# A change to a kernel

A Trainium2 kernel in raw Bass. Each change is traced through the code before it is run; then its result is given, and at the end why.

## The inputs

From the reference program:

~~~python
D_MODEL = 1024
BATCH = 1
SEQ = 1024
DEPTH = 1
DEC_BATCH = 8
DEC_SEQ = 1
PAST_LEN = 8192
PAGE_SIZE = 128
CONV_WIDTH = 3
CONV_A_WIDTH = D_MODEL // 2
SSM_WIDTH = D_MODEL // 2
SSM_GROUP = 16
SSM_GROUPS = SSM_WIDTH // SSM_GROUP
SSM_STATE = 64
D_FF = 2816
PLE_DIM = 256
NORM_EPS = 1e-6
DT_MIN = 1e-3
DT_MAX = 1e-1
IN_PROJ_WIDTH = 3 * CONV_A_WIDTH + SSM_WIDTH + 2 * D_MODEL
SPLITS = (CONV_A_WIDTH, 2 * CONV_A_WIDTH, 3 * CONV_A_WIDTH,
          3 * CONV_A_WIDTH + SSM_WIDTH, 3 * CONV_A_WIDTH + SSM_WIDTH + D_MODEL)
kernel_name = "hybrid_shortconv_s5_convffn_step"
~~~

The reference program's inputs, by name, type and shape:

~~~text
x_prompt: float32 [1, 1024, 1024]
x_sample: float32 [8, 1, 1024]
p_prompt: float32 [1, 1, 1024, 256]
p_sample: float32 [1, 8, 1, 256]
state_conv_a: float32 [1, 8, 2, 512]
state_ssm_re: float32 [1, 8, 32, 64]
state_ssm_im: float32 [1, 8, 32, 64]
state_ffn_conv: float32 [1, 8, 2, 2816]
norm_mix: float32 [1, 1024]
w_in: float32 [1, 1024, 4096]
conv_a_w: float32 [1, 3, 512]
conv_a_b: float32 [1, 512]
w_out_a: float32 [1, 512, 1024]
log_dt: float32 [1, 32]
lam_re: float32 [1, 32, 64]
lam_im: float32 [1, 32, 64]
b_re: float32 [1, 32, 64, 16]
b_im: float32 [1, 32, 64, 16]
c_re: float32 [1, 32, 16, 64]
c_im: float32 [1, 32, 16, 64]
d_skip: float32 [1, 512]
w_glu_a: float32 [1, 512, 1024]
w_glu_b: float32 [1, 512, 1024]
w_o: float32 [1, 1024, 1024]
norm_ffn: float32 [1, 1024]
w_up: float32 [1, 1024, 5632]
ffn_conv_w: float32 [1, 3, 2816]
ffn_conv_b: float32 [1, 2816]
w_down: float32 [1, 2816, 1024]
norm_ple: float32 [1, 1024]
w_ple_gate: float32 [1, 1024, 1024]
w_ple: float32 [1, 256, 1024]
norm_final: float32 [1024]
~~~

## The kernel

This version passes the check below. Parts that the changes do not touch are left out, as marked.

~~~python
import math
from contextlib import ExitStack
import concourse.bass as bass
from concourse import mybir
F32 = mybir.dt.float32
F32R = mybir.dt.float32r
I32 = mybir.dt.int32
ALU = mybir.AluOpType
ACT = mybir.ActivationFunctionType
P = 128
D = 1024
SEQ = 1024
NB = 8
T = SEQ + NB
NCH = 3
TN = T // NCH
DT = D // P
CA = D // 2
CT = CA // P
FF = 2816
FT = FF // P
FP = FT // 2
# ... lines 23 to 27 left out
G = 32
NJ = G // 2
HG = 16
NS = 64
CH = 8
NC = SEQ // CH
NBLK = NC // CH
UC = NC + NB
UW = NC + 2 * NB
SW = 2 * NB + NC
# ... lines 38 to 46 left out
NPOW = A_BLOCK(3, 1) + 1
# ... lines 48 to 50 left out
N_U, N_P2, G_P2 = 0, 4, 4
N_P3, G_P3 = 16, 16
N_P4, G_P4 = 32, 32
N_P5, G_P5 = 56, 48
N_A0, G_A0 = 64, 56
N_P6, G_P6 = 65, 57
N_END, G_END = N_P6 + 12 * (FP - 1), G_P6 + 4 * (FP - 1)
N_DOWN_END = N_END + 3
N_P7, G_P7 = N_DOWN_END + DT, G_END + 3
# ... lines 60 to 71 left out
def M_YO(q):
    return M_IN(CT) + 4 * q
# ... lines 74 to 85 left out
        self.eng, self.sem, self.n, self.i, self.per = eng, sem, 0, None, 0
    def link(self, ins):
        ins.then_inc(self.sem, 1)
        self.n += 1
        self.eng.wait_ge(self.sem, self.n if self.i is None else self.i * self.per + self.n)
# ... lines 91 to 96 left out
def decoder_step(nc, a, out):
    ctx = ExitStack()
    with ctx:
        def sem(name):
            return ctx.enter_context(nc.semaphore(name))
# ... lines 102 to 106 left out
        D0 = C0 + 8 * TB4
        E0 = D0 + 8 * TB4
        def at(name, shape, off, dt=F32):
            return nc.alloc_sbuf_tensor_at(name, shape, dt, offset=off)
        XH = at("XH", [P, DT * T], A0, F32R)
        XL = at("XL", [P, DT * T], A0 + 8 * TB4, F32R)
# ... lines 113 to 127 left out
        GH = at("GH", [P, 2 * T], B0, F32R)
        GL = at("GL", [P, 2 * T], B0 + 2 * TB4, F32R)
# ... lines 130 to 135 left out
        LDT = at("LDT", [NJ, 2], tiny0 + 1024)
        DTM = at("DTM", [NJ, 2], tiny0 + 1056)
        E1 = at("E1", [NJ, P], tiny0 + 1088)
        E2 = at("E2", [NJ, P], tiny0 + 1600)
        E3 = at("E3", [NJ, P], tiny0 + 2112)
        EI = at("EI", [NJ, P], tiny0 + 2624, I32)
        KF = at("KF", [NJ, 2, P], tiny0 + 3136)
        CS = at("CS", [NJ, 2, P], tiny0 + 4160)
        Q1 = at("Q1", [NJ, 4, P], tiny0 + 5184)
# ... lines 145 to 150 left out
        DHW = at("DHW", [P, 2 * D], C0, F32R)
        DLW = at("DLW", [P, 2 * D], C0 + 8192, F32R)
# ... lines 153 to 158 left out
        W2 = at("W2", [P, 2, NJ, (CH + 1) * HG], D0)
        S = at("S", [P, NJ, 2, SW], D0)
        SC = [at(f"SC{q}", [P, CH, UC], D0 + 32 * SW * q) for q in range(CT)]
        UU = [at(f"U{b}", [P, CH, UW], (D0 + 18560, C0 + 16384)[b // 2] + 4 * CH * UW * (b % 2)) for b in range(4)]
# ... lines 163 to 169 stand in the diff
        RS = at("RS", [P, T], E0)
        W0 = E0 + TB4
        WST = at("WST", [P, 2, D], W0)
        WH = at("WH", [P, 2 * D], W0 + 8192, F32R)
        WL = at("WL", [P, 2 * D], W0 + 16384, F32R)
        T0 = W0 + 24576
        TA = at("TA", [P, T], T0)
        TBf = at("TB", [P, T], T0 + TB4)
        TC = at("TC", [P, T], T0 + 2 * TB4)
# ... lines 179 to 183 left out
        k0 = T0 + 3 * TB4
# ... lines 185 to 187 left out
        CB = at("CB", [P, CT + FT, 2 * NB], k0 + 1024 + 544)
        LAST = at("LAST", [P, CT + FT, NB + 2], k0 + 1568 + 1664)
        FS = at("FS", [P, 2, NJ, NB + 1], k0 + 3232 + 1056)
        S0 = at("S0", [P, 2, NJ, NB], k0 + 4288 + 1152)
# ... lines 192 to 197 stand in the diff
        PS = ctx.enter_context(nc.psum_tensor("PS", [P, 8, 512], F32))
        xscr = nc.dram_tensor("xscr", [DT, P, T], F32, kind="Internal").ap()
        uscr = nc.dram_tensor("uscr", [CA, T], F32, kind="Internal").ap()
        yscr = nc.dram_tensor("yscr", [G, P, UC], F32, kind="Internal").ap()
# ... lines 202 to 204 left out
        s_lam = sem("s_lam")
# ... lines 206 to 211 left out
        s_md = sem("s_md")
        s_mf = sem("s_mf")
        s_stage = [sem("s_stage0"), sem("s_stage1")]
        s_wh = sem("s_wh")
        s_wl = sem("s_wl")
        s_po = sem("s_po")
        s_ev = sem("s_ev")
# ... lines 219 to 228 left out
        s_xl = sem("s_xl")
        s_nm = sem("s_nm")
        s_rt = sem("s_rt")
        s_dv = sem("s_dv")
# ... lines 233 to 244 left out
        s_us = [sem(f"s_us{q}") for q in range(CT)]
        s_ul = [sem(f"s_ul{q}") for q in range(CT)]
        s_uz = sem("s_uz")
        s_scan = sem("s_scan")
        s_w2s = sem("s_w2s")
# ... lines 250 to 256 stand in the diff
        s_va = sem("s_va")
        s_vh = sem("s_vh")
# ... lines 259 to 270 left out
        s_ge = sem("s_ge")
        s_g = sem("s_g")
        s_gh = sem("s_gh")
        s_gl = sem("s_gl")
        s_pc = sem("s_pc")
# ... lines 276 to 292 left out
        def bank(k):
            return PS[:, 6 + k % 2, :]
# ... lines 295 to 299 left out
        def tile(t, m):
            return t[:, bass.ts(m, T)]
        def power_rows(eng, link, o, v, js, n, tmp, sign, between=()):
# ... lines 303 to 321 left out
        def _(sp):
            win = a["w_in"][0].rearrange("(k p) n -> p k n", p=P)
            wup = a["w_up"][0].rearrange("(k p) n -> p k n", p=P)
# ... lines 325 to 331 left out
            def load(slot, src, tiles=DT, off=0):
                dst = WST[:, slot, off * P:(off + tiles) * P].rearrange("p (k n) -> p k n", n=P)
                sp.dma_start(dst, src).then_inc(s_stage[slot], 16)
            def tiles_of(w, col):
                return w[:, :, bass.ts(col, P)]
# ... lines 337 to 357 left out
            for q in (2, 3):
                sp.wait_ge(s_wl, q - 1)
# ... lines 360 to 368 left out
            def conv_group(g):
                q, part = divmod(g - G_P2, 3)
                sp.wait_ge(s_wl, g - 1)
                load(g % 2, tiles_of(win, (IN_H, IN_C, IN_B)[part] + q))
            def load_u(q, U):
                src = uscr[q * P:(q + 1) * P, :].rearrange("(g h) t -> h g t", h=HG)
                for r in range(CH):
                    i = CH - 1 - r
                    sp.dma_start(U[r * HG:(r + 1) * HG, :, NB:NB + NC], src[:, :, i * NC:(i + 1) * NC]).then_inc(s_ul[q], 16)
                sp.dma_start(U[0:HG, :, 0:NB], src[:, :, SEQ:T]).then_inc(s_ul[q], 16)
                sp.dma_start(U[P - HG:P, :, NB + NC:UW], src[:, :, SEQ:T]).then_inc(s_ul[q], 16)
            def states_turn(q):
                sp.wait_ge(s_scan, q + 1)
                sp.dma_start(sscr[q], S[:, 4 * q:4 * q + 4, :, 0:UC]).then_inc(s_sst, 16)
                sp.wait_ge(s_sst, 16 * (q + 1))
                for c in range(2):
                    for two in range(2):
                        rows = SC[q][c * NS:(c + 1) * NS, :, :].rearrange("n (j two) u -> n two j u", two=2)[:, two]
                        sp.dma_start(rows, sscr[q, two * NS:(two + 1) * NS, :, c, :]).then_inc(s_sc[q], 16)
# ... lines 388 to 393 left out
            conv_group(G_P2 + 2)
            sp.wait_ge(s_uz, 2)
            for q in (2, 3):
                sp.wait_ge(s_us[q], 32)
# ... lines 398 to 406 stand in the diff
            for r in range(CH):
                i = CH - 1 - r
# ... lines 409 to 450 stand in the diff
                load(0, tiles_of(win, m + IN_GS))
                sp.wait_ge(s_wl, m * 2 + G_P4)
                load(1, tiles_of(wgb, m), CT)
                load(1, tiles_of(wga, m), CT, CT)
            with sp.Fori(0, 4) as i:
                for j in range(2):
                    sp.wait_ge(s_wl, i * 2 + (G_P5 + j - 1))
                    load(j, tiles_of(wo, i * 2 + j))
                for j in range(2):
                    if j == 0:
                        sp.wait_ge(s_tl, DT + 1)
                    sp.wait_ge(s_ev, i * 2 + (N_P5 + j - 1))
# ... lines 463 to 480 stand in the diff
                sp.wait_ge(s_wl, G_P7 + m - 1)
                load((G_P7 + m) % 2, tiles_of(wgt, m))
# ... lines 483 to 485 left out
            with sp.Fori(0, 3) as i:
                for j in range(2):
                    sp.wait_ge(s_wl, i * 2 + (G_P7L + j - 1))
# ... lines 489 to 500 left out
            sp.wait_ge(s_po, N_P8)
            sp.dma_start(GF[:, :], a["norm_final"].rearrange("(o n) -> o n", o=1).to_broadcast([P, D])).then_inc(s_gf, 16)
            for t in range(DT + 1):
                sp.wait_ge(s_ev, N_P8 + t + 1)
# ... lines 505 to 512 left out
        def _(pool):
# ... lines 514 to 581 left out
            pool.wait_ge(s_ev, N_DOWN_END)
# ... lines 583 to 590 left out
        def _(act):
            own = _Steps(act, s_ac)
            copy = lambda o, i, f=ACT.Copy, **k: nc.scalar.activation(o, i, f, **k)
            def hi(g, slot, n_first, tiles=DT, i=None, per_trip=0):
                act.wait_ge(s_stage[slot], _stage_count(g, i, per_trip))
                if n_first is not None:
                    act.wait_ge(s_po, n_first)
                copy(WH[:, slot * D:slot * D + tiles * P], WST[:, slot, 0:tiles * P]).then_inc(s_wh, 1)
            def evict_misc(k, o, i, **kw):
                act.wait_ge(s_md, k + 1)
                copy(o, i, **kw).then_inc(s_mf, 1)
            def split_hi(count, xt, m, gain, sq, sums):
                if not isinstance(sums, int):
                    act.wait_ge(s_acc, sums)
                copy(tile(XH, m), xt, scale=gain).then_inc(s_xh, 1)
                if isinstance(sums, int):
                    act.wait_ge(s_acc, sums)
                copy(sq[:, :], xt, ACT.Square).then_inc(s_sq, 1)
            def rms(count, n):
                act.wait_ge(s_nm, count)
                copy(v3(RS[:, :]), set3(n + 1), ACT.Sqrt, bias=EP[:, :], scale=1.0 / D).then_inc(s_rt, 1)
# ... lines 612 to 617 left out
            def x_evict(t):
                w = P if t < DT else NB
                act.wait_ge(s_xt, 2 * t + 1)
                copy(X3[:, 0:4, t * P:t * P + w], bank(0)[:, :].rearrange("p (m t) -> p m t", t=P)[:, :, 0:w]).then_inc(s_xe[0], 1)
            def split_x(c):
                for r in range(2):
                    act.wait_ge(s_xe[r], 3 * (c + 1))
# ... lines 625 to 632 stand in the diff
            def roots(c):
                act.wait_ge(s_xq, 3 * c + 3)
                copy(SSQ[:, 1, 3 * c:3 * c + 3], SSQ[:, 0, 3 * c:3 * c + 3], ACT.Sqrt,
                     bias=EP[:, :], scale=1.0 / D).then_inc(s_xs, 1)
            def rs_evict(c):
                evict_misc(M_RS[c], RS[:, UCOL[c]:UCOL[c + 1]], bank(M_RS[c])[:, 0:UCOL[c + 1] - UCOL[c]])
            def store_u(q):
                act.wait_ge(s_ev, N_U + q + 1)
# ... lines 641 to 648 left out
            x_evict(2)
            evict_misc(M_VEC, KV[:, :], bank(M_VEC)[:, 0:NK1 + NK2])
# ... lines 651 to 661 stand in the diff
            for c in range(2):
                act.wait_ge(s_md, M_CT + c + 1)
                both = bank(M_CT + c)[:, :].rearrange("p (j two h) -> p two j h", two=2, h=HG)
                for two in range(2):
                    rows = slice(two * NS, two * NS + NS)
                    last = copy(CTT[rows, c, :, :], both[rows, two], scale=(1.0, -1.0)[c])
# ... lines 668 to 674 stand in the diff
                rs_evict(c)
            hi(3, 1, N_U + 2)
            evict_misc(M_CB, CB[:, :, :], bank(M_CB)[:, 0:(CT + FT) * 16].rearrange("p (t n) -> p t n", n=16))
            evict_misc(M_S0, S0[:, :, :, :], bank(M_S0)[:, 0:256].rearrange("p (c j b) -> p c j b", c=2, b=NB))
            act.wait_ge(s_ang, 1)
            copy(CS[:, :, :], KF[:, :, :], ACT.Sin).then_inc(s_sin, 1)
# ... lines 681 to 691 left out
            act.wait_ge(s_xl1, NCH * DT)
# ... lines 693 to 701 left out
            def evict_states(q):
                for j in range(4):
                    k = M_IN(q) + j
                    evict_misc(k, S[:, 4 * q + j, :, NB:SW], bank(k)[:, 0:2 * UC].rearrange("p (c n) -> p c n", n=UC))
# ... lines 706 to 717 stand in the diff
                     bias=KV[:, K_CAB + q:K_CAB + q + 1]).then_inc(s_cb, 1)
            def va_hi(q):
# ... lines 720 to 724 left out
                copy(tile(VA, VA_HI[q]), TA[:, :]).then_inc(s_vh, 1)
# ... lines 726 to 746 left out
            evict_y(0)
            tap(3)
            hi(G_P3 + 1, 1, N_P3, CT)
# ... lines 750 to 764 stand in the diff
                     TA[:, 0:SEQ].rearrange("p (i k b) -> p i k b", i=CH, k=CH),
# ... lines 766 to 773 stand in the diff
                for j in range(2):
                    n, g = N_P4 + 3 * j, G_P4 + 2 * j
                    hi(g + 1, 1, i * 6 + n, DT, i, 4)
                    hi(g + 2, 0, i * 6 + (n + 1), DT, i, 4)
                    act.wait_ge(s_ev, i * 6 + (n + 1))
                    copy(TA[:, :], TA[:, :], ACT.Sigmoid).then_inc(s_sg, 1)
                    act.wait_ge(s_po, i * 6 + (n + 2))
                    act.wait_ge(s_tf, i * 2 + (j + 1))
                    copy(v3(TBf[:, :]), set3(n + 1), ACT.Sigmoid).then_inc(s_ev, 1)
                    act.wait_ge(s_tf, i * 2 + (j + 2))
                    copy(tile(TH, i * 2 + j), TA[:, :]).then_inc(s_th, 1)
            with act.Fori(0, 4) as i:
                for j in range(2):
                    m = i * 2 + j
                    hi(G_P5 + j + 1, (j + 1) % 2, i * 2 + (N_P5 + j), DT, i, 2)
                    act.wait_ge(s_ev, i * 2 + (N_P5 + j + 1))
# ... lines 790 to 792 left out
            def hi_down(p, n_before):
                act.wait_ge(s_dst, p * 16 + 16)
                act.wait_ge(s_po, n_before)
                copy(DHW[:, :], DST[:, :, :].rearrange("p f n -> p (f n)")).then_inc(s_dh, 1)
# ... lines 797 to 800 left out
            def gelu(f):
                act.wait_ge(s_fc, f + 1)
                copy(TBf[:, :], TBf[:, :], ACT.Gelu_apprx_tanh).then_inc(s_ge, 1)
            def split_g(f, j):
                act.wait_ge(s_g, f + 1)
                copy(tile(GH, j), TC[:, :]).then_inc(s_gh, 1)
# ... lines 807 to 822 left out
            def p_hi(k):
                act.wait_ge(s_md, M_PT + k + 1)
                if k < 4:
                    kk, h = divmod(k, 2)
                    copy(PH[:, kk * T + 512 * h:kk * T + 512 * (h + 1)], bank(M_PT + k)[:, :]).then_inc(s_ph, 1)
                else:
                    copy(PH[:, :].rearrange("p (k t) -> p k t", t=T)[:, :, SEQ:T],
                         bank(M_PT + k)[:, 0:2 * NB].rearrange("p (k t) -> p k t", t=NB)).then_inc(s_ph, 1)
            split_g(FT - 2, 0)
            hi(G_END + 2, 1, N_END + 1)
            hi_down(FP - 1, N_END)
            p_hi(0)
# ... lines 835 to 848 stand in the diff
                split_hi(None, tile(XT, m), m, KV[:, K_PLE + m:K_PLE + m + 1], TC, DT + m + 1)
            def states_out(k):
                if k < 7:
                    w = 512 if k < 6 else 256
                    evict_misc(M_OUT + k, OST[:, 512 * k:512 * k + w], bank(M_OUT + k)[0:NB + 2, 0:w])
                else:
                    evict_misc(M_OUT + k, SST[:, 512 * (k - 7):512 * (k - 6)], bank(M_OUT + k)[0:NB + 1, :])
# ... lines 856 to 866 stand in the diff
            for m in range(2, DT):
# ... lines 868 to 871 left out
            for t in range(DT + 1):
                w = P if t < DT else NB
                act.wait_ge(s_po, N_P8 + t + 1)
                if t >= 4:
                    act.wait_ge(s_ev, N_P8 + t - 3)
                ssq, root = (TSC[0:w, k + t % 4:k + t % 4 + 1] for k in (0, 4))
                own.link(copy(TC[0:w, 0:D], out_banks(t).rearrange("p a b -> p (a b)"), ACT.Square, accum_out=ssq))
                copy(root, ssq, ACT.Sqrt, bias=EP[0:w, :], scale=1.0 / D).then_inc(s_ss, 1)
        @block.vector
        def _(dve):
# ... lines 882 to 885 left out
            def exp_small(o, x, e1, e2, ei):
                link(ts_(x, x, -87.0, 88.0, ALU.max, ALU.min))
                link(ts_(e1, x, 1.0 / math.log(2.0), MAGIC, ALU.mult, ALU.add))
                link(ts_(e1, e1, MAGIC, None, ALU.subtract))
                link(stt(x, e1, -0.693359375, x, ALU.mult, ALU.add))
                link(stt(x, e1, 2.12194440e-4, x, ALU.mult, ALU.add))
                link(ts_(e2, x, 1.0 / 5040, None, ALU.mult))
                for d in (720, 120, 24, 6, 2, 1):
                    link(stt(e2, e2, 1.0 / d, x, ALU.add, ALU.mult))
                link(ts_(e1, e1, 127.0, 8388608.0, ALU.add, ALU.mult))
                link(nc.vector.tensor_copy(ei, e1))
                link(stt(o, e2, 1.0, ei.bitcast(F32), ALU.add, ALU.mult))
            X3 = XT[:, :].rearrange("p (m t) -> p m t", t=T)
            def x_evict(t):
                w = P if t < DT else NB
                dve.wait_ge(s_xt, 2 * t + 2)
                nc.vector.tensor_copy(X3[:, 4:8, t * P:t * P + w],
                                      bank(1)[:, :].rearrange("p (m t) -> p m t", t=P)[:, :, 0:w]).then_inc(s_xe[1], 1)
            def split_x(c):
                for r in range(2):
                    dve.wait_ge(s_xe[r], 3 * (c + 1))
                for m in range(DT):
                    u = slice(UCOL[c], UCOL[c + 1])
                    dve.wait_ge(s_xh1, DT * c + m + 1)
                    stt(tile(XL, m)[:, u], tile(XT, m)[:, u], KV[:, K_MIX + m:K_MIX + m + 1], tile(XH, m)[:, u].bitcast(F32),
                        ALU.mult, ALU.subtract).then_inc(s_xl1, 1)
# ... lines 912 to 914 left out
                nc.vector.reciprocal(r, r).then_inc(s_rs, 1)
# ... lines 916 to 926 stand in the diff
            dtb = DTM[:, :].unsqueeze(2).to_broadcast([NJ, 2, NS])
# ... lines 928 to 942 left out
            ts_(KF[:, :, :], KF[:, :, :], -3.1415925, 3.1415925, ALU.max, ALU.min).then_inc(s_ang, 1)
# ... lines 944 to 950 stand in the diff
                stt(tile(XL, m), xt, gain, tile(XH, m).bitcast(F32), ALU.mult, ALU.subtract).then_inc(s_xl, 1)
            def evict_u(q):
                n = N_U + q
                dve.wait_ge(s_po, n + 1)
                if q >= 2:
                    dve.wait_ge(s_us[q - 2], 32)
                if q == 0:
                    dve.wait_ge(s_mf, M_RS[2] + 1)
                tt(US[:, q, :], PS[:, 3 * (n % 2) + 2, SEQ - UCOL[2]:T - UCOL[2]], RS[:, SEQ:T], ALU.mult)
                o = (TA, TBf)[q % 2][:, 0:SEQ].rearrange("p (i k b) -> p i k b", i=CH, k=CH)
                last = None
                for c in range(NCH):
                    u0, u1 = UCOL[c], min(UCOL[c + 1], SEQ)
                    i0 = PS[:, 3 * (n % 2) + c, 0:u1 - u0].rearrange("p (b k i) -> p i k b", k=CH, i=CH)
                    i1 = RS[:, u0:u1].rearrange("p (b k i) -> p i k b", k=CH, i=CH)
                    last = tt(o[:, :, :, u0 // 64:u1 // 64], i0, i1, ALU.mult)
# ... lines 967 to 972 stand in the diff
            link(nc.vector.memset(AP[:, A_POW(0, 1), :], 0.0))
            link(tt(AP[:, A_POW(1, 0):A_POW(1, 1) + 1, :], CS[:, :, :], mag, ALU.mult))
            are, aim = AP[:, A_POW(1, 0), :], AP[:, A_POW(1, 1), :]
            link(tt(E1[:, :], lre, lre, ALU.mult))
# ... lines 977 to 1005 left out
            nc.vector.tensor_copy(Q1[:, 0, 0:1], AP[:, r(8, 0), 0:1]).then_inc(s_pow, 1)
            def recip(count):
                dve.wait_ge(s_rt, count)
                link(nc.vector.reciprocal(RS[:, :], RS[:, :]))
# ... lines 1010 to 1026 stand in the diff
            mt = MT[:, 0:NJ * HG].rearrange("p (j h) -> p j h", h=HG)
            link(tt(BB[:, 0], BN[:, 0], cf[0], ALU.mult))
            link(tt(mt, BN[:, 1], cf[1], ALU.mult))
            link(tt(BB[:, 0], BB[:, 0], mt, ALU.subtract))
# ... lines 1031 to 1046 left out
            def scan_levels(first, end):
                for lv in range(first, end):
                    d = 1 << lv
                    w = NBLK - d
                    cmac2(blk[:, :, :, CH - 1, d:], blk[:, :, :, CH - 1, 0:w], A_BLOCK(lv, 0), w)
# ... lines 1052 to 1070 left out
            def scan_spread(q):
# ... lines 1072 to 1107 left out
            def conv_c(q):
                n = N_P2 + 3 * q
                scaled(n + 1, TBf[:, :])
                dve.wait_ge(s_ev, n + 2)
                tt(TBf[:, :], TBf[:, :], TA[:, :], ALU.mult).then_inc(s_ci, 1)
                dve.wait_ge(s_ci, q + 1)
                nc.vector.tensor_copy(LAST[:, q, :], TBf[:, SEQ - 2:T])
            def conv_b(q):
# ... lines 1116 to 1119 left out
                dve.wait_ge(s_ev, n + 3)
                tt(TA[:, :], TA[:, :], TC[:, :], ALU.mult).then_inc(s_va, 1)
                dve.wait_ge(s_va, q + 1)
            def va_lo(q):
                dve.wait_ge(s_vh, q + 1)
                tt(tile(VA, VA_HI[q] + 1), TA[:, :], tile(VA, VA_HI[q]).bitcast(F32), ALU.subtract).then_inc(s_vl, 1)
# ... lines 1126 to 1128 left out
            dve.wait_ge(s_md, M_G)
# ... lines 1130 to 1137 left out
            dve.wait_ge(s_mf, M_IN(CT))
            nc.vector.memset(S[:, :, :, 0:1], 0.0)
            scan_steps(1, 4)
            conv_b(1)
            va_lo(1)
# ... lines 1143 to 1157 stand in the diff
            conv_b(3)
            va_lo(3)
            dve.wait_ge(s_vl, CT)
            nc.vector.tensor_copy(SSC[:, 0:1], EP[:, :]).then_inc(s_yl2, 1)
            dve.wait_ge(s_md, M_YO(CT))
            with dve.Fori(0, 4) as i:
                for j in range(2):
# ... lines 1165 to 1171 left out
                    dve.wait_ge(s_po, i * 4 + (n + 2))
                    tt(v3(tile(TF, i * 2 + j)), set3(n + 1), v3(tile(TF, i * 2 + j)), ALU.mult).then_inc(s_ev, 1)
                dve.wait_ge(s_yg, i * 3 + 3)
                tt(tile(YGL, i), TC[:, :], tile(YGH, i).bitcast(F32), ALU.subtract).then_inc(s_yl2, 1)
            dve.wait_ge(s_yl2, CT + 1)
            nc.vector.tensor_copy(SSC[:, 0:1], EP[:, :]).then_inc(s_tf, 1)
            nc.vector.tensor_copy(SSC[:, 1:2], EP[:, :]).then_inc(s_tl, 1)
            with dve.Fori(0, 4) as i:
                own.enter(i, 2)
                for j in range(2):
# ... lines 1182 to 1185 left out
                    dve.wait_ge(s_ev, i * 6 + (n + 2))
                    dve.wait_ge(s_po, i * 6 + (n + 3))
                    tt(v3(TBf[:, :]), set3(n + 2), v3(TBf[:, :]), ALU.mult).then_inc(s_ev, 1)
                    dve.wait_ge(s_ev, i * 6 + (n + 3))
# ... lines 1190 to 1193 left out
                    tt(tile(TL, m), TA[:, :], tile(TH, m).bitcast(F32), ALU.subtract).then_inc(s_tl, 1)
# ... lines 1195 to 1212 left out
            def conv_a(f):
                dve.wait_ge(s_fb, f + 1)
                conv(TBf, TA, f + CT, f, FT, K_FW).then_inc(s_fc, 1)
            def up_b(f, j, n, wait_n):
                dve.wait_ge(s_gl, f + 1)
                scaled(n, TC[:, :], wait_n)
                dve.wait_ge(s_ev, wait_n + 1)
                dve.wait_ge(s_ge, f + 1)
                tt(TC[:, :], TC[:, :], TBf[:, :], ALU.mult).then_inc(s_g, 1)
                dve.wait_ge(s_gh, f + 1)
                tt(tile(GL, j), TC[:, :], tile(GH, j).bitcast(F32), ALU.subtract).then_inc(s_gl, 1)
            def down(n, wait_n, ms):
                for m in ms:
                    dve.wait_ge(s_po, wait_n + (m + 1))
                    xm = v3(tile(XT, m))
                    tt(xm, set3(n + m), xm, ALU.add).then_inc(s_ev, 1)
            dve.wait_ge(s_acc, DT + 1)
            nc.vector.tensor_copy(SSC[:, 2:3], EP[:, :]).then_inc(s_gl, 1)
# ... lines 1231 to 1244 left out
            def p_lo(k):
                dve.wait_ge(s_ph, k + 1)
                if k < 4:
                    kk, h = divmod(k, 2)
                    w = slice(kk * T + 512 * h, kk * T + 512 * (h + 1))
                    tt(PL[:, w], bank(M_PT + k)[:, :], PH[:, w].bitcast(F32), ALU.subtract).then_inc(s_mf, 1)
                else:
                    w3 = lambda t: t.rearrange("p (k t) -> p k t", t=T)[:, :, SEQ:T]
                    tt(w3(PL[:, :]), bank(M_PT + k)[:, 0:2 * NB].rearrange("p (k t) -> p k t", t=NB),
                       w3(PH[:, :].bitcast(F32)), ALU.subtract).then_inc(s_mf, 1)
            up_b(FT - 2, 0, N_END, N_END)
            p_lo(0)
            p_lo(1)
# ... lines 1258 to 1266 stand in the diff
                if m:
                    split_lo(DT + m - 1, tile(XT, m - 1), m - 1, KV[:, K_PLE + m - 1:K_PLE + m])
            recip(2)
            def ple(m, n_g, n_p, wg, wp):
                dve.wait_ge(s_po, wg + 1)
                tt(v3(TA[:, :]), set3(n_g), v3(RS[:, :]), ALU.mult).then_inc(s_ev, 1)
                dve.wait_ge(s_sp, m + 1)
                dve.wait_ge(s_po, wp + 1)
                if not isinstance(m, int) or m:
                    dve.wait_ge(s_xo, m)
                tt(v3(TBf[:, :]), set3(n_p), v3(TA[:, :]), ALU.mult).then_inc(s_ev, 1)
                dve.wait_ge(s_ev, wp + 1)
                tt(tile(XT, m), tile(XT, m), TBf[:, :], ALU.add).then_inc(s_xo, 1)
# ... lines 1280 to 1286 left out
            for t in range(DT + 1):
# ... lines 1288 to 1293 left out
                stt(OUTT[t % NOUT][0:w, :], out_banks(t).rearrange("p a b -> p (a b)"), root, GF[0:w, :],
                    ALU.mult, ALU.mult).then_inc(s_ev, 1)
        @block.tensor
        def _(pe):
            mm, tr = nc.tensor.matmul, nc.tensor.transpose
            def product(n, wait_n, slot_off, ks, xh, xl, ready=None, wh=WH, wl=WL):
                if not isinstance(wait_n, int) or wait_n >= 2:
                    pe.wait_ge(s_ev, wait_n - 1)
                last = None
                for k in range(ks):
                    if ready is not None:
                        ready(k)
                    w = slice(slot_off + k * P, slot_off + (k + 1) * P)
                    for r, (ww, xx) in enumerate(((wh, xh), (wh, xl), (wl, xh))):
                        for c in range(NCH):
                            cols = slice(k * T + c * TN, k * T + (c + 1) * TN)
                            last = mm(PS[:, 3 * (n % 2) + c, 0:TN], ww[:, w], xx[:, cols],
                                      start=(k == 0 and r == 0), stop=(k == ks - 1 and r == 2))
                last.then_inc(s_po, 1)
# ... lines 1313 to 1318 left out
            def sum_squares(n, tiles):
                if n:
                    pe.wait_ge(s_ev, n)
                pe.wait_ge(s_acc, tiles)
                last = None
                for c in range(NCH):
                    last = mm(PS[:, 3 * ((n + 1) % 2) + c, 0:TN], ONES[:, :], RS[:, c * TN:(c + 1) * TN], start=True, stop=True)
                last.then_inc(s_nm, 1)
# ... lines 1327 to 1458 left out
            def outputs(q):
# ... lines 1460 to 1464 left out
                for s in range(4):
# ... lines 1466 to 1471 left out
                    last.then_inc(s_md, 1)
# ... lines 1473 to 1489 left out
            def out_a(n, wait_n, g):
                group(g)
                pe.wait_ge(s_ev, wait_n - 1)
                for k in range(CT):
                    pe.wait_ge(s_vl, k + 1)
                    w = slice(D + k * P, D + (k + 1) * P)
                    for r, (ww, lo) in enumerate(((WH, 0), (WH, 1), (WL, 0))):
                        x = tile(VA, VA_HI[k] + lo)
                        for c in range(NCH):
                            last = mm(PS[:, 3 * (n % 2) + c, 0:TN], ww[:, w], x[:, c * TN:(c + 1) * TN],
                                      start=(k == 0 and r == 0), stop=(k == CT - 1 and r == 2))
                last.then_inc(s_po, 1)
            def gate(n, wait_n, g):
                group(g)
# ... lines 1504 to 1511 stand in the diff
                    gate(n + 2, i * 4 + (n + 2), i * 4 + (g + 2))
            def glu(n, wait_n, g):
                group(g)
                product(n + 1, wait_n + 1, D, CT, YGH, YGL, lambda k: pe.wait_ge(s_yl2, k + 2))
                product(n + 2, wait_n + 2, D + CT * P, CT, YGH, YGL)
# ... lines 1517 to 1525 left out
            with pe.Fori(0, 4) as i:
                for j in range(2):
# ... lines 1528 to 1539 stand in the diff
                last = None
                for k in range(2):
                    if ready is not None:
                        ready(k)
# ... lines 1544 to 1549 stand in the diff
            with pe.Fori(0, FP - 1) as p:
                for j in range(4):
                    group(p * 4 + (G_P6 + j))
                    product(N_P6 + j, p * 12 + (N_P6 + j), ((G_P6 + j) % 2) * D, DT, XH, XL)
                down(N_P6 + 4, p * 12 + (N_P6 + 4), p)
            def transpose_p(k):
# ... lines 1556 to 1561 left out
                    for kk in range(PT):
                        last = tr(b[:, kk * NB:(kk + 1) * NB], PSS[:, kk * P:(kk + 1) * P], IDN[0:NB, 0:NB])
# ... lines 1564 to 1577 stand in the diff
                    for t in range(4 * k, min(4 * k + 4, CT + FT)):
                        last = tr(b[0:NB + 2, (t - 4 * k) * P:(t - 4 * k + 1) * P], LAST[:, t, :], IDN[:, :])
                else:
                    for r in range(4):
# ... lines 1582 to 1591 stand in the diff
            down_out(N_PW0, N_PW0, 0, PH, PL, PHW, PLW)
            for k in range(8, 15):
                states_out(k)
# ... lines 1595 to 1603 left out
            for t in range(DT + 1):
                w = P if t < DT else NB
                if t:
                    pe.wait_ge(s_ev, max(N_P8, N_P8 + t - 3))
# ... lines 1608 to 1612 left out
                last.then_inc(s_po, 1)
# ... lines 1614 to 1637 left out
~~~

## The check

Each version is built for the chip and then run in the instruction-level simulator with its race detector on. The run must end, and the outputs must be finite and agree with the reference within bounds. A version can fail by a data race, a semaphore race, a deadlock, NaN or inf, wrong values, a read of memory that it has not written, or a refusal by the build. The simulator fills memory that was never written with NaN and refuses most reads of bytes that still belong to an earlier tile.

## Change 1, to the kernel above

~~~diff
--- before.py
+++ after.py
@@ -163,7 +163,6 @@
         GB = at("GB", [2 * HG, NJ, P], B0)
         BBP = at("BBP", [P, 2, NJ, 2 * HG], B0 + 8192)
         APT = at("APT", [P, NPOW, NJ], D0 + 27776)
-        YST = at("YST", [P, 2, 2, UC], D0 + 27776 + 4 * NPOW * NJ)
         YGH = at("YGH", [P, CT * T], D0, F32R)
         YGL = at("YGL", [P, CT * T], D0 + CT * TB4, F32R)
         VA_HI = (4, 6, 0, 2)
@@ -192,6 +191,7 @@
         PSS = at("PSS", [NB, PLE], k0 + 5440)
         US = at("US", [P, CT, NB], k0 + 5440 + 1024)
         SSQ = at("SSQ", [P, 2, 16], k0 + 5440 + 1024)
+        YST = [at(f"YST{b}", [P, 2, UC], D0 + 30464 + 8 * UC * b) for b in range(2)]
         EP = at("EP", [P, 1], k0 + 6464 + 128)
         TSC = at("TSC", [P, 8], T0)
         SSC = at("SSC", [P, 4], k0 + 6592 + 32)
@@ -250,7 +250,8 @@
         s_wc = sem("s_wc")
         s_sst = sem("s_sst")
         s_sc = [sem(f"s_sc{q}") for q in range(CT)]
-        s_ys = [sem("s_ys0"), sem("s_ys1")]
+        s_y0 = [sem(f"s_y0{r}") for r in range(2)]
+        s_ys = [sem(f"s_ys{q}") for q in range(CT)]
         s_yl = sem("s_yl")
         s_ci = sem("s_ci")
         s_cb = sem("s_cb")
@@ -398,9 +399,9 @@
                 load_u(q, UU[q])
                 conv_group(G_P2 + 1 + q)
             conv_group(G_P2 + 5)
+            conv_group(G_P2 + 6)
             sp.wait_ge(s_w2, 1)
             sp.dma_start(w2scr, W2[:, :, :, HG:HG + P]).then_inc(s_w2s, 16)
-            conv_group(G_P2 + 6)
             conv_group(G_P2 + 7)
             sp.wait_ge(s_mf, M_G + 4)
             sp.wait_ge(s_z, 1)
@@ -409,42 +410,48 @@
                 for two in range(2):
                     rows = TO[r * HG:(r + 1) * HG, :, :].rearrange("h (j two) n -> h two j n", two=2)[:, two]
                     sp.dma_start(rows[:, :, i * HG:P], GB[two * HG:(two + 1) * HG, :, 0:P - i * HG]).then_inc(s_to, 16)
+            conv_group(G_P2 + 8)
+            conv_group(G_P2 + 9)
             sp.wait_ge(s_w2s, 16)
             for c in range(2):
                 for two in range(2):
                     rows = WC[c * NS:(c + 1) * NS, :, :].rearrange("n (j two) m -> n two j m", two=2)[:, two]
                     sp.dma_start(rows, w2scr[two * NS:(two + 1) * NS, c, :, :]).then_inc(s_wc, 16)
-            for g in range(G_P2 + 8, G_P2 + 12):
-                conv_group(g)
-            states_turn(0)
-            def p3_loads(i, j):
-                m = i * 2 + j
+            conv_group(G_P2 + 10)
+            conv_group(G_P2 + 11)
+            def gate_load(m, i, j):
                 sp.wait_ge(s_wl, i * 4 + (G_P3 + 2 * j - 1))
                 load(0, tiles_of(win, m + IN_GA))
-                if isinstance(i, int):
-                    states_turn((1, 3)[j])
+            def out_load(m, i, j):
                 sp.wait_ge(s_wl, i * 4 + (G_P3 + 2 * j))
                 load(1, tiles_of(woa, m), CT)
-                if isinstance(i, int):
-                    if j == 0:
-                        states_turn(2)
-                    sp.wait_ge(s_md, M_YO(j) + 4)
-                    load_u(2 + j, UU[j])
+            gate_load(0, 0, 0)
+            out_load(0, 0, 0)
+            for q in range(3):
+                states_turn(q)
+            gate_load(1, 0, 1)
+            states_turn(3)
+            for q in (2, 3):
+                sp.wait_ge(s_md, M_YO(q - 2) + 4)
+                load_u(q, UU[q - 2])
+            out_load(1, 0, 1)
             def y_loads(i):
                 for r in range(2):
-                    sp.wait_ge(s_ys[r], 32 if isinstance(i, int) else 32 * CT)
+                    sp.wait_ge(s_y0[r], 32)
+                if not isinstance(i, int):
+                    for q in range(1, CT):
+                        sp.wait_ge(s_ys[q], 64)
                 sp.wait_ge(s_yl2, i + 1)
                 for g in range(8):
                     sp.dma_start(TA[g * HG:(g + 1) * HG, 0:SEQ].rearrange("h (i c) -> h i c", c=NC),
                                  yscr[i * 8 + g].rearrange("(i h) c -> h i c", h=HG)[:, :, 0:NC]).then_inc(s_yl, 16)
                     sp.dma_start(TA[g * HG:(g + 1) * HG, SEQ:T], yscr[i * 8 + g, 0:HG, NC:UC]).then_inc(s_yl, 16)
                 sp.dma_start(TBf[:, :], uscr[bass.ts(i, P), :]).then_inc(s_yl, 16)
-            p3_loads(0, 0)
-            p3_loads(0, 1)
             y_loads(0)
             with sp.Fori(1, 4) as i:
-                p3_loads(i, 0)
-                p3_loads(i, 1)
+                for j in range(2):
+                    gate_load(i * 2 + j, i, j)
+                    out_load(i * 2 + j, i, j)
                 y_loads(i)
             with sp.Fori(0, DT) as m:
                 sp.wait_ge(s_wl, m * 2 + (G_P4 - 1))
@@ -463,18 +470,20 @@
                     sp.dma_start((TA, TBf)[j][:, :], xscr[i * 2 + j]).then_inc(s_xr[j], 16)
             sp.wait_ge(s_wl, G_A0 - 1)
             load(0, tiles_of(wup, 0))
+            sp.wait_ge(s_wl, G_P6 - 1)
+            load(G_P6 % 2, tiles_of(wup, FT))
             sp.wait_ge(s_po, N_P5 + DT)
             sp.dma_start(PST[:, :, :], a["p_prompt"][0, 0].rearrange("(t p) d -> p t d", p=P)).then_inc(s_p, 16)
             sp.dma_start(PSS[:, :], a["p_sample"][0, :, 0, :]).then_inc(s_p, 16)
             sp.dma_start(DST[:, :, :], wdn[:, 0:2, :]).then_inc(s_dst, 16)
             with sp.Fori(0, FP - 1) as p:
-                for j, col in ((0, p * 2 + FT), (1, p * 2 + 1), (2, p * 2 + (FT + 1)), (3, p * 2 + 2)):
+                for j, col in ((1, p * 2 + 1), (2, p * 2 + (FT + 1)), (3, p * 2 + 2), (4, p * 2 + (FT + 2))):
                     sp.wait_ge(s_wl, p * 4 + (G_P6 + j - 1))
                     load((G_P6 + j) % 2, tiles_of(wup, col))
                     if j == 3:
                         sp.wait_ge(s_dl, p + 1)
                         sp.dma_start(DST[:, :, :], wdn[:, bass.ds(p * 2 + 2, 2), :]).then_inc(s_dst, 16)
-            for j, col in enumerate((2 * FT - 2, FT - 1, 2 * FT - 1)):
+            for j, col in ((1, FT - 1), (2, 2 * FT - 1)):
                 sp.wait_ge(s_wl, G_END + j - 1)
                 load((G_END + j) % 2, tiles_of(wup, col))
             for m in range(2):
@@ -625,8 +634,8 @@
                 for m in range(DT):
                     copy(tile(XH, m)[:, UCOL[c]:UCOL[c + 1]], tile(XT, m)[:, UCOL[c]:UCOL[c + 1]],
                          scale=KV[:, K_MIX + m:K_MIX + m + 1]).then_inc(s_xh1, 1)
-            def squares(c):
-                for t in range(3 * c, 3 * c + 3):
+            def squares(first, end):
+                for t in range(first, end):
                     act.wait_ge(s_xt, 2 * t + 2)
                     rows, ssq = (XN[:, t, :], SSQ[:, 0, t:t + 1]) if t < DT else (XS[:, :], SSQ[0:NB, 0, t:t + 1])
                     copy(rows, rows, ACT.Square, accum_out=ssq).then_inc(s_xq, 1)
@@ -651,11 +660,11 @@
             act.wait_ge(s_mf, M_VEC + 1)
             split_x(0)
             hi(1, 1, None)
-            squares(0)
+            squares(0, 2)
             for t in range(3, 6):
                 x_evict(t)
             split_x(1)
-            squares(1)
+            squares(2, 6)
             for t in range(6, 9):
                 x_evict(t)
             split_x(2)
@@ -668,7 +677,7 @@
                 last.then_inc(s_mf, 1)
             roots(0)
             roots(1)
-            squares(2)
+            squares(6, 9)
             roots(2)
             hi(2, 0, N_U + 1)
             for c in range(3):
@@ -706,12 +715,15 @@
             def evict_y(q):
                 for s in range(4):
                     k = M_YO(q) + s
-                    if 4 * q + s >= 2:
-                        act.wait_ge(s_ys[s % 2], 16 * ((4 * q + s) // 2))
-                    evict_misc(k, YST[:, s % 2, :, :], bank(k)[:, 0:2 * UC].rearrange("p (g c) -> p g c", c=UC))
+                    if q == 0:
+                        yt, landed = YST[s % 2], s_y0[s % 2]
+                        if s >= 2:
+                            act.wait_ge(landed, 16)
+                    else:
+                        yt, landed = SC[q - 1][:, 2 * s:2 * s + 2], s_ys[q]
+                    evict_misc(k, yt[:, :, :], bank(k)[:, 0:2 * UC].rearrange("p (g c) -> p g c", c=UC))
                     act.wait_ge(s_mf, k + 1)
-                    act.dma_start(yscr[8 * q + 2 * s:8 * q + 2 * s + 2].rearrange("g p c -> p g c"),
-                                  YST[:, s % 2, :, :]).then_inc(s_ys[s % 2], 16)
+                    act.dma_start(yscr[8 * q + 2 * s:8 * q + 2 * s + 2].rearrange("g p c -> p g c"), yt[:, :, :]).then_inc(landed, 16)
             def tap(q):
                 act.wait_ge(s_ci, q + 1)
                 copy(TA[:, :], TBf[:, :], ACT.Identity, scale=KV[:, K_CAW + 2 * CT + q:K_CAW + 2 * CT + q + 1],
@@ -750,15 +762,16 @@
             evict_y(1)
             va_hi(3)
             evict_y(2)
-            evict_y(3)
             def tiles_p3(i):
                 for j in range(2):
                     n, g = N_P3 + 2 * j, G_P3 + 2 * j
                     m = i * 2 + j
                     hi(g + 2, 0, i * 4 + (n + 1), DT, i, 4)
+                    if isinstance(i, int) and i == 0 and j == 0:
+                        evict_y(CT - 1)
                     act.wait_ge(s_ev, i * 4 + (n + 1))
                     copy(tile(TF, m), tile(TF, m), ACT.Sigmoid).then_inc(s_sa, 1)
-                    if j == 0 or not isinstance(i, int):
+                    if j == 0 or not isinstance(i, int) or i == 0:
                         hi(g + 3, 1, i * 4 + (n + 2), CT, i, 4)
                 act.wait_ge(s_y, i + 1)
                 copy(TC[:, 0:SEQ].rearrange("p (b k i) -> p i k b", k=CH, i=CH),
@@ -766,8 +779,11 @@
                      ACT.Gelu_apprx_tanh).then_inc(s_yg, 1)
                 copy(TC[:, SEQ:T], TA[:, SEQ:T], ACT.Gelu_apprx_tanh).then_inc(s_yg, 1)
                 act.wait_ge(s_yg, i * 3 + 2)
+                if isinstance(i, int) and i == 0:
+                    act.wait_ge(s_ys[1], 64)
                 copy(tile(YGH, i), TC[:, :]).then_inc(s_yg, 1)
-            with act.Fori(0, 3) as i:
+            tiles_p3(0)
+            with act.Fori(1, 3) as i:
                 tiles_p3(i)
             tiles_p3(3)
             with act.Fori(0, 4) as i:
@@ -835,14 +851,16 @@
             p_hi(1)
             p_hi(2)
             p_hi(3)
-            p_hi(4)
             hi(G_P7, 0, N_END + 2)
             conv_tap(FT - 1)
             gelu(FT - 1)
+            for c in range(NCH):
+                act.wait_ge(s_g, FT + c)
+                copy(tile(GH, 1)[:, c * TN:(c + 1) * TN], TC[:, c * TN:(c + 1) * TN]).then_inc(s_gh, 1)
+            p_hi(4)
             act.wait_ge(s_dst, FP * 16 + 16)
             act.wait_ge(s_md, M_PT + 5)
             copy(PHW[:, :], DST[:, :, :].rearrange("p f n -> p (f n)")).then_inc(s_dh, 1)
-            split_g(FT - 1, 1)
             hi(G_P7 + 1, 1, N_DOWN_END)
             for m in range(DT):
                 act.wait_ge(s_ev, N_DOWN_END + m + 1)
@@ -856,11 +874,9 @@
             def ple_gate(m, n):
                 act.wait_ge(s_ev, n + 1)
                 copy(TA[:, :], TA[:, :], ACT.Sigmoid).then_inc(s_sp, 1)
+            rms(2, N_P7)
             hi(G_P7L, 0, N_PW0)
-            for k in range(4):
-                states_out(k)
-            rms(2, N_P7)
-            for k in range(4, 15):
+            for k in range(15):
                 states_out(k)
             ple_gate(0, N_P7)
             ple_gate(1, N_G1)
@@ -916,11 +932,11 @@
             for t in range(3):
                 x_evict(t)
             split_x(0)
-            dve.wait_ge(s_lam, 48)
-            exp_small(DTM[:, :], LDT[:, :], E1[:, 0:2], E2[:, 0:2], EI[:, 0:2])
             for t in range(3, 6):
                 x_evict(t)
             split_x(1)
+            dve.wait_ge(s_lam, 48)
+            exp_small(DTM[:, :], LDT[:, :], E1[:, 0:2], E2[:, 0:2], EI[:, 0:2])
             for t in range(6, 9):
                 x_evict(t)
             split_x(2)
@@ -944,7 +960,6 @@
             inverse_roots(0)
             inverse_roots(1)
             link(tt(two(E3[:, :]), two(lre), dtb, ALU.mult))
-            exp_small(Q1[:, 0, :], E3[:, :], E1[:, :], E2[:, :], EI[:, :])
             inverse_roots(2)
             def split_lo(count, xt, m, gain):
                 dve.wait_ge(s_xh, count + 1)
@@ -967,6 +982,7 @@
                 last.then_inc(s_ev, 1)
             evict_u(0)
             evict_u(1)
+            exp_small(Q1[:, 0, :], E3[:, :], E1[:, :], E2[:, :], EI[:, :])
             dve.wait_ge(s_sin, 1)
             mag = Q1[:, 0:1, :].to_broadcast([NJ, 2, P])
             link(nc.vector.memset(AP[:, A_POW(0, 0), :], 1.0))
@@ -1010,17 +1026,17 @@
             def scaled(n, o, wait_n=None):
                 dve.wait_ge(s_po, (n if wait_n is None else wait_n) + 1)
                 tt(v3(o), set3(n), v3(RS[:, :]), ALU.mult).then_inc(s_ev, 1)
+            evict_u(2)
             dve.wait_ge(s_pow, 1)
             link(nc.vector.tensor_copy(AP[:, A_CHUNK(1, 0):A_CHUNK(1, 0) + 2, :], AP[:, r(8, 0):r(8, 0) + 2, :]))
             r = A_CHUNK
             cmul(r(2, 0), r(1, 0), r(1, 0), 1)
             cmul(r(3, 0), r(1, 0), r(2, 0), 2)
             cmul(r(5, 0), r(1, 0), r(4, 0), 4)
-            evict_u(2)
+            evict_u(3)
             for k in range(3):
                 cmul(A_BLOCK(k + 1, 0), A_BLOCK(k, 0), A_BLOCK(k, 0), 1)
             nc.vector.tensor_copy(Q1[:, 0, 0:1], AP[:, NPOW - 1, 0:1]).then_inc(s_pow, 1)
-            evict_u(3)
             dve.wait_ge(s_mf, M_AP + 1)
             dve.wait_ge(s_bn, 32)
             cf = [APT[:, COEF + c, :].unsqueeze(2).to_broadcast([P, NJ, HG]) for c in range(2)]
@@ -1143,15 +1159,14 @@
             scan_steps(4, 6)
             conv_h(2)
             scan_steps(6, CH)
-            scan_levels(0, 1)
             conv_c(2)
-            scan_levels(1, 4)
+            scan_levels(0, 4)
             scan_samples()
+            scan_spread(0)
             conv_b(2)
             va_lo(2)
-            scan_spread(0)
+            scan_spread(1)
             conv_h(3)
-            scan_spread(1)
             scan_spread(2)
             conv_c(3)
             scan_spread(3)
@@ -1258,9 +1273,26 @@
             up_a(FT - 1, N_END + 1, N_END + 1)
             p_lo(2)
             p_lo(3)
+            conv_a(FT - 1)
+            dve.wait_ge(s_gl, FT)
+            for c in range(NCH):
+                u = slice(c * TN, (c + 1) * TN)
+                n = N_END + 2
+                if c < NCH - 1:
+                    dve.wait_ge(s_pc, c + 1)
+                else:
+                    dve.wait_ge(s_po, n + 1)
+                tb = tt(TC[:, u], PS[:, 3 * (n % 2) + c, 0:TN], RS[:, u], ALU.mult)
+                if c < NCH - 1:
+                    link(tb)
+                else:
+                    tb.then_inc(s_ev, 1)
+                    dve.wait_ge(s_ev, n + 1)
+                dve.wait_ge(s_ge, FT)
+                tt(TC[:, u], TC[:, u], TBf[:, u], ALU.mult).then_inc(s_g, 1)
+                dve.wait_ge(s_gh, FT + c)
+                tt(tile(GL, 1)[:, u], TC[:, u], tile(GH, 1)[:, u].bitcast(F32), ALU.subtract).then_inc(s_gl, 1)
             p_lo(4)
-            conv_a(FT - 1)
-            up_b(FT - 1, 1, N_END + 2, N_END + 2)
             for m in range(DT + 1):
                 if m < DT:
                     down(N_DOWN_END, N_DOWN_END, (m,))
@@ -1504,8 +1536,12 @@
                 product(n, wait_n, 0, DT, XH, XL)
             gate(N_P3, N_P3, G_P3)
             outputs(2)
+            out_a(N_P3 + 1, N_P3 + 1, G_P3 + 1)
             outputs(3)
-            with pe.Fori(0, 4) as i:
+            gate(N_P3 + 2, N_P3 + 2, G_P3 + 2)
+            out_a(N_P3 + 3, N_P3 + 3, G_P3 + 3)
+            gate(N_P3 + 4, N_P3 + 4, G_P3 + 4)
+            with pe.Fori(1, 4) as i:
                 for j in range(2):
                     n, g = N_P3 + 2 * j, G_P3 + 2 * j
                     out_a(n + 1, i * 4 + (n + 1), i * 4 + (g + 1))
@@ -1528,12 +1564,15 @@
                     group(i * 2 + (G_P5 + j))
                     product(N_P5 + j, i * 2 + (N_P5 + j), j * D, DT, TH, TL, lambda k: pe.wait_ge(s_tl, k + 2))
             group(G_A0)
-            product(N_A0, N_A0, 0, DT, XH, XL, lambda k: pe.wait_ge(s_xl, k + 1))
-            sum_squares(N_A0, DT + 1)
+            norm_sums = lambda n, k, tiles: sum_squares(n, tiles) if k == DT - 1 else None
+            product(N_A0, N_A0, 0, DT, XH, XL, lambda k: (norm_sums(N_A0, k, DT + 1), pe.wait_ge(s_xl, k + 1)))
             rms_read(1)
             def down(n, wait_n, p):
                 pe.wait_ge(s_dl, p + 1)
                 for m in range(DT):
+                    if isinstance(p, int) and m == 0:
+                        down_columns(n)
+                        continue
                     down_out(n + m, wait_n + m, m, GH, GL, ready=None if m else lambda k: pe.wait_ge(s_gl, p * 2 + (2 + k)))
             def down_out(n, wait_n, m, xh, xl, wh=DHW, wl=DLW, ready=None):
                 pe.wait_ge(s_ev, wait_n - 1)
@@ -1544,6 +1583,27 @@
                     w = slice(k * D + m * P, k * D + (m + 1) * P)
                     for r, (ww, xx) in enumerate(((wh, xh), (wh, xl), (wl, xh))):
                         for c in range(NCH):
+                            last = mm(PS[:, 3 * (n % 2) + c, 0:TN], ww[:, w], xx[:, k * T + c * TN:k * T + (c + 1) * TN],
+                                      start=(k == 0 and r == 0), stop=(k == 1 and r == 2))
+                last.then_inc(s_po, 1)
+            def product_columns(n, slot_off):
+                pe.wait_ge(s_ev, n - 1)
+                for c in range(NCH):
+                    for k in range(DT):
+                        w = slice(slot_off + k * P, slot_off + (k + 1) * P)
+                        for r, (ww, xx) in enumerate(((WH, XH), (WH, XL), (WL, XH))):
+                            last = mm(PS[:, 3 * (n % 2) + c, 0:TN], ww[:, w], xx[:, k * T + c * TN:k * T + (c + 1) * TN],
+                                      start=(k == 0 and r == 0), stop=(k == DT - 1 and r == 2))
+                    last.then_inc(s_pc if c < NCH - 1 else s_po, 1)
+            def down_columns(n):
+                pe.wait_ge(s_ev, n - 1)
+                pe.wait_ge(s_gl, FT)
+                for k in range(2):
+                    w = slice(k * D, k * D + P)
+                    for c in range(NCH):
+                        if k == 1:
+                            pe.wait_ge(s_gl, FT + 1 + c)
+                        for r, (ww, xx) in enumerate(((DHW, GH), (DHW, GL), (DLW, GH))):
                             last = mm(PS[:, 3 * (n % 2) + c, 0:TN], ww[:, w], xx[:, k * T + c * TN:k * T + (c + 1) * TN],
                                       start=(k == 0 and r == 0), stop=(k == 1 and r == 2))
                 last.then_inc(s_po, 1)
@@ -1564,14 +1624,17 @@
                 last.then_inc(s_md, 1)
             for j in range(3):
                 group(G_END + j)
-                product(N_END + j, N_END + j, ((G_END + j) % 2) * D, DT, XH, XL)
+                if j < 2:
+                    product(N_END + j, N_END + j, ((G_END + j) % 2) * D, DT, XH, XL)
+                else:
+                    product_columns(N_END + j, ((G_END + j) % 2) * D)
                 if j == 0:
                     pe.wait_ge(s_p, 32)
-                for k in ((0, 1), (2, 3, 4), ())[j]:
+                for k in ((0, 1), (2, 3), (4,))[j]:
                     transpose_p(k)
             down(N_DOWN_END, N_DOWN_END, FP - 1)
             group(G_P7)
-            product(N_P7, N_P7, 0, DT, XH, XL, lambda k: pe.wait_ge(s_xl, DT + k + 1))
+            product(N_P7, N_P7, 0, DT, XH, XL, lambda k: (norm_sums(N_P7, k, 2 * DT + 1), pe.wait_ge(s_xl, DT + k + 1)))
             def states_out(k):
                 b = misc(M_OUT + k)
                 if k < 7:
@@ -1582,10 +1645,7 @@
                         c, j = divmod(4 * (k - 7) + r, NJ)
                         last = tr(b[0:NB + 1, r * P:(r + 1) * P], FS[:, c, j, :], IDN[:, :])
                 last.then_inc(s_md, 1)
-            for k in range(4):
-                states_out(k)
-            sum_squares(N_P7, 2 * DT + 1)
-            for k in range(4, 8):
+            for k in range(8):
                 states_out(k)
             rms_read(2)
             pe.wait_ge(s_dl, FP + 1)
~~~

### Trace

1. The diff in order.
- YST: one tile becomes two [P,2,UC] tiles at D0+30464.
- s_y0 (two) and s_ys (four) replace s_ys (two).
- SP: w2 store, WC loads, states_turn, load_u and gate/out loads are reordered.
- SP: group G_P6 is loaded early; the FF loop runs j=1..4.
- ACT: squares are re-ranged, evict_y uses SC[q-1] for q≥1, evict_y(3) moves into tiles_p3(0), which is unrolled.
- ACT tail: GH tile 1 by columns, p_hi(4) later, rms(2) earlier.
- DVE: exp_small twice, evict_u, the scans and the last up_b by columns.
- PE: out_a and outputs(3) swapped, sum_squares inside the products, product_columns, down_columns, transpose_p(4) later.

2. Does the new YST fit? UC=136, so each tile is 8*136=1088 bytes, ending at D0+30464+2176=D0+32640. E0 is D0+8*4128=D0+33024. APT starts at D0+27776 with 64*NPOW bytes, and 30464-27776=2688=42*64. NPOW's layout is left out; 42 would be the old address. U1 ends at D0+18560+9216=D0+27776. No overlap with U1, APT or E0 shows.

3. SC as staging. SC[q] is at D0+4608q, 4352 bytes. evict_y(1..3) writes SC[0..2] in slices 2s:2s+2, shape [P,2,136], matching the bank view. outputs(q-1) read SC[q-1]; ACT waits `s_md` for a matmul of outputs(q), which PE issues later, and matmuls complete in program order. The SC load itself was waited for by PE before that. The write is ordered.

4. YGH over SC. YGH tile 0 spans D0..D0+4128, touching SC[0] only, whose DMAs are q=1: `act.wait_ge(s_ys[1], 64)` covers all four. Tiles 1 to 3 (4128..16512) touch SC[0..3]. They follow `s_y`, fed by y_loads(i≥1), which waits 64 on s_ys[1..3]. YGL tile 0 (16512..20640) touches SC[3] and U0, read by PE; DVE has `wait_ge(s_md, M_YO(CT))` first. Closed.

5. Counts: q=0 puts two DMAs on each s_y0; s=2,3 wait 16, then y_loads waits 32, with one DMA in flight per semaphore. yscr 0..7 are exactly q=0's rows. Each s_ys[q] is waited only at its full 64.

6. Can SP now block before states_turn(0)? out_load(0) waits s_wl≥16, so group 15 must be lowered, which by slot reuse needs po 14. hi(16) stands in left-out lines before evict_y(0), since hi(17) is printed right after tap(3). PE's third bank turn in outputs(0), s=2, needs a bank freed by evict_y(0), which follows hi(16) on ACT and so po 15. So products through n=14 already precede that in the passing code. No cycle. gate_load(1) waits 17, group 16, also before evict_y(0). out_load(1) waits 18, group 17; hi(17)'s own waits are only po 16 and the load already issued.

7. tiles_p3(0): hi(18) waits po 17 (gate 16). evict_y(3) needs outputs(3), after out_a(17). out_a needs s_ev 16 and s_vl 4, from conv_b(3) and va_hi(3), which precedes evict_y(2). Then DVE passes M_YO(4), raises s_ev to 17; ACT takes hi(19) at po 18. For j=1: hi(20) at po 19, hi(21) at po 20, admitted by `or i == 0`. PE's unrolled 17, 18, 19, 20 join Fori(1,4) at out_a(21). Counts match.

8. WC after conv_group(9): s_wl≥G_P2+8 needs group G_P2+7 lowered, hence group 5's product of phase 2. outputs come much later (step 6). The wait for s_w2s by writers of S stands in lines left out and is not altered.

9. Prologue. squares cover 0..1, 2..5, 6..8 once each; roots(c) waits 3c+3, and roots(0), roots(1) follow squares(2,6). exp_small(Q1) still precedes the wait s_sin and the use of mag; E3 is linked. evict_u(3) now precedes s_pow 2: would PE hold product 3 behind M_AP's transpose? PE's order there is left out; nothing printed shows it. evict_u(3) needs s_us[1], from store_u(1) after s_ev 2.

10. Scans: each scan_spread previously ran with conv buffers live between conv_h and conv_c or conv_c and conv_b, so its scratch is not those buffers; `scan_spread(0)` before conv_b(2) adds no new conflict.

11. FF loads: G_P6=57, slot 1, column FT=22. p=9, j=4 gives group 97=G_END, column 18+24=42=2FT-2. Then 98 and 99 get FT-1 and 2FT-1. The columns and slots match.

12. sum_squares at k=7 of product 64: sums write banks 3-5, the product banks 0-2; it waits s_ev 64, so product 63 is evicted. s_acc 9 comes from ACT and the accumulator, not from this product. N_P7=196 is even as well, banks 3-5, with s_ev 196 waited. The start flags clear other banks only. ACT's rms(2) before states_out needs only that s_nm, which PE raises before states_out.

13. Last column product, n=187: PE waits s_ev 186, banks 3,4,5 in turn, raising s_pc, s_pc, s_po. DVE reads bank 3 while PE writes 4; TensorE and VectorE collide, as the Trainium skill's PSUM page states, only in one bank and quadrant. The TC read after write is linked, or waits s_ev 188 for c=2.

14. Counts with FT=22: s_gl is 1+21=22 after f=20. s_g and s_gh are 21, then 22, 23, 24; both sides wait FT+c. s_gl goes 23, 24, 25; down_columns waits 22, then 23+c. GH/GL tile 1 had its last reader in down(9), issued before product_columns. down_columns uses banks 0-2 after s_ev 187; the next down_out waits 188. TC's Square follows s_ev 189. All ordered.

15. Was s_pc already raised elsewhere? It is declared in the passing code, and no printed line uses it; left-out lines decide. No fault is shown.

16. transpose_p(4) needs p_lo(2), before DVE's column loop; p_hi(4) follows the GH copies on ACT, and p_lo(4) follows DVE's loop. PE reaches the transpose without needing either. No cycle.

17. The riskiest new access is evict_y into SC under YGH; `act.wait_ge(s_ys[1], 64)` and the 64-waits in y_loads close it. Residual doubt lies in left-out orders (steps 9 and 15). The forecast is a pass.

Verdict before the run: it passes the check (chance of passing: 76 in 100).

### Result

The version passed the check.

## Why change 1 passed

A near version failed with a data race:

~~~text
RaceCondition: Single-core race (core 0)
WRITE(YST2_137) without proper synchronization with prior op READ(S0_131) which is DVE instruction #311, but this WRITE is only synchronized with DVE instructions through #300.
Prior Instruction I-2353 : DVE TensorCopy wait:S[s_dv]>=186 out=[dt.float32@S_99_set+1280:[[4608, 128], [144, 8], [1, 8]]] in=[dt.float32@S0_131_set+32:[[256, 128], [8, 4], [128, 2], [1, 8]]]  update:S[s_scan]++1
Current Instruction I-1176 : ACT Activation wait:S[s_md]>=41 out=[dt.float32@YST2_137_set:[[272, 128], [1, 272]]] in=[dt.float32@PS_set+3072:[[4096, 128], [1, 272]], 0, 1, 0] func=ActivationFunctionType.Copy  update:S[s_mf]++1
~~~

From that version to this one (the hunks that bear on the fault; 2 others are left out):

~~~diff
--- before.py
+++ after.py
@@ -192,5 +192,5 @@
         US = at("US", [P, CT, NB], k0 + 5440 + 1024)
         SSQ = at("SSQ", [P, 2, 16], k0 + 5440 + 1024)
-        YST = [at(f"YST{b}", [P, 2, UC], off) for b, off in enumerate((D0 + 30464, D0 + 30464 + 8 * UC, k0 + 5440))]
+        YST = [at(f"YST{b}", [P, 2, UC], D0 + 30464 + 8 * UC * b) for b in range(2)]
         EP = at("EP", [P, 1], k0 + 6464 + 128)
         TSC = at("TSC", [P, 8], T0)
@@ -436,6 +437,9 @@
             out_load(1, 0, 1)
             def y_loads(i):
-                for r in range(3):
-                    sp.wait_ge(s_ys[r], 16 * len(range(r, 4 if isinstance(i, int) else 4 * CT, 3)))
+                for r in range(2):
+                    sp.wait_ge(s_y0[r], 32)
+                if not isinstance(i, int):
+                    for q in range(1, CT):
+                        sp.wait_ge(s_ys[q], 64)
                 sp.wait_ge(s_yl2, i + 1)
                 for g in range(8):
@@ -712,11 +716,13 @@
                 for s in range(4):
                     k = M_YO(q) + s
-                    r = (4 * q + s) % 3
-                    if 4 * q + s >= 3:
-                        act.wait_ge(s_ys[r], 16 * ((4 * q + s) // 3))
-                    evict_misc(k, YST[r][:, :, :], bank(k)[:, 0:2 * UC].rearrange("p (g c) -> p g c", c=UC))
+                    if q == 0:
+                        yt, landed = YST[s % 2], s_y0[s % 2]
+                        if s >= 2:
+                            act.wait_ge(landed, 16)
+                    else:
+                        yt, landed = SC[q - 1][:, 2 * s:2 * s + 2], s_ys[q]
+                    evict_misc(k, yt[:, :, :], bank(k)[:, 0:2 * UC].rearrange("p (g c) -> p g c", c=UC))
                     act.wait_ge(s_mf, k + 1)
-                    act.dma_start(yscr[8 * q + 2 * s:8 * q + 2 * s + 2].rearrange("g p c -> p g c"),
-                                  YST[r][:, :, :]).then_inc(s_ys[r], 16)
+                    act.dma_start(yscr[8 * q + 2 * s:8 * q + 2 * s + 2].rearrange("g p c -> p g c"), yt[:, :, :]).then_inc(landed, 16)
             def tap(q):
                 act.wait_ge(s_ci, q + 1)
@@ -774,4 +780,6 @@
                 copy(TC[:, SEQ:T], TA[:, SEQ:T], ACT.Gelu_apprx_tanh).then_inc(s_yg, 1)
                 act.wait_ge(s_yg, i * 3 + 2)
+                if isinstance(i, int) and i == 0:
+                    act.wait_ge(s_ys[1], 64)
                 copy(tile(YGH, i), TC[:, :]).then_inc(s_yg, 1)
             tiles_p3(0)
~~~

The riskiest part is the output staging. ACT copies output banks into spare SBUF while DVE is still scanning later state groups.

The near version's third tile was at `k0 + 5440`. `S0` is at `k0 + 4288 + 1152`, the same byte, and holds 1024 bytes. The message shows ACT writing `YST2` after `s_md` 41, ordered only behind DVE #300. DVE #311, which no wait orders before that write, reads `S0` from element 32, which is j=4..7: group 1's copy that increments `s_scan`. `YST2` first serves q=0, s=2, and group 0's outputs need not wait for group 1's scan.

This version keeps two tiles at `D0 + 30464`, used for q=0 only. For q≥1 it stages in `SC[q - 1]`, whose 4352 bytes lie inside the 4608 bytes of S group q-1 (both step by 4608 from D0). The wait for outputs q's `s_md` orders the write behind the previous outputs' matmuls; a skill page says matmuls complete in program order. Most of the body of `outputs` is not printed.

`act.wait_ge(s_ys[1], 64)` holds YGH tile 0 until SC[0]'s four stores have landed. For tiles 1 to 3, `y_loads` waits 64 on each later `s_ys`. The deciding rule, that a write over bytes another engine has read needs synchronization with that read, comes from the message.

On a chip. No chip run of this version is shown, and a pass in the simulator leaves that open.

The trace in hindsight. The forecast was right. Steps 3 to 5 decided it, on the SC staging and its completion waits.

Step 10 is false: "each scan_spread previously ran with conv buffers live between conv_h and conv_c or conv_c and conv_b". Before the change `scan_spread(0)` ran after `va_lo(2)` and before `conv_h(3)`; only spreads 1, 2 and 3 fit the words. Its conclusion survives, because spread 3 already ran between `conv_c(3)` and `conv_b(3)`.

Step 3 left out that SC[q-1] also overlays S. Steps 2 (NPOW), 3 (PE's waits), 6 (hi(16)), 8 (writers of S), 9 (PE's order) and 15 (`s_pc`) rested on left-out lines. The pass settles those doubts for the simulator only.

To carry over. When a staging tile is moved onto another tile's bytes, compute both address ranges and find the last reader of the old tile, including readers for later loop groups. Then name the wait that orders that reader before the first new write.
